# A change to a kernel

A Trainium2 kernel in Tile. Each change is traced through the code before it is run; then its result is given, and at the end why.

## The inputs

From the reference program:

~~~python
D_MODEL = 1024
BATCH = 1
SEQ = 512
DEPTH = 2
NUM_META = 16
MIX_WIDTH = D_MODEL
ATTN_HEADS = D_MODEL // 256
QK_NOPE_DIM = 128
QK_ROPE_DIM = 64
V_HEAD_DIM = 128
Q_LORA_RANK = 3 * D_MODEL // 8
KV_LORA_RANK = D_MODEL // 4
ATTN_WIDTH = ATTN_HEADS * V_HEAD_DIM
ATTN_SCALE = 1.0 / math.sqrt(QK_NOPE_DIM + QK_ROPE_DIM)
ROPE_THETA = 10000.0
Q_BLOCK = 128
SSM_WIDTH = MIX_WIDTH - ATTN_WIDTH
SSM_GROUP = 16
SSM_GROUPS = SSM_WIDTH // SSM_GROUP
SSM_STATE = 64
SSM_CHUNK = 128
DT_MIN = 0.001
DT_MAX = 0.1
IN_WIDTH = Q_LORA_RANK + KV_LORA_RANK + QK_ROPE_DIM + SSM_WIDTH
FFN_HIDDEN = -(-8 * D_MODEL // (3 * 256)) * 256
RMS_EPS = 1e-6
kernel_name = "hymba_mla_s5_hybrid_block"
~~~

The reference program's inputs, by name, type and shape:

~~~text
x: float32 [1, 512, 1024]
meta_tokens: float32 [16, 1024]
norm_mix_g: float32 [2, 1024]
w_in: float32 [2, 1024, 1216]
q_norm_g: float32 [2, 384]
w_uq: float32 [2, 384, 768]
kv_norm_g: float32 [2, 256]
w_ukv: float32 [2, 256, 1024]
ssm_a_re: float32 [2, 32, 64]
ssm_a_im: float32 [2, 32, 64]
ssm_log_dt: float32 [2, 32]
ssm_b_re: float32 [2, 32, 64, 16]
ssm_b_im: float32 [2, 32, 64, 16]
ssm_c_re: float32 [2, 32, 16, 64]
ssm_c_im: float32 [2, 32, 16, 64]
ssm_d: float32 [2, 512]
w_glu: float32 [2, 512, 512]
attn_out_g: float32 [2, 512]
ssm_out_g: float32 [2, 512]
w_o: float32 [2, 1024, 1024]
norm_ffn_g: float32 [2, 1024]
w_gate: float32 [2, 1024, 2816]
w_up: float32 [2, 1024, 2816]
w_down: float32 [2, 2816, 1024]
final_norm_g: float32 [1024]
~~~

## The kernel

This version passes the check below.

~~~python
import math
from contextlib import ExitStack
import numpy as np
import concourse.bass as bass
import concourse.tile as tile
from concourse import mybir
from concourse._compat import with_exitstack
F32 = mybir.dt.float32
F32R = mybir.dt.float32r
BF16 = mybir.dt.bfloat16
I32 = mybir.dt.int32
AF = mybir.ActivationFunctionType
ALU = mybir.AluOpType
AX = mybir.AxisListType
D = 1024
SEQ = 512
DEPTH = 2
NM = 16
L = SEQ + NM
HALF = L // 2
NH = 4
G = 32
HC = 16
CT = 8
PAIRS = 15
SINGLES = 5
NC = L // CT
FFN = 2816
NHT = FFN // 128
EPS = 1e-6
SCALE = 1.0 / math.sqrt(192.0)
FFN_PHASES = (7, 7, 8)
WEAVE = ((4, 2, 2), (1, 1, 1))
MAGIC = 12582912.0
GLU_FIRST = (1, 1)
WIN = ([0, 1, 2, 3, 4, 5, 6, 7, 8, 9], [4, 5, 0, 7, 8, 9, 6, 1, 2, 3])
BUFS = (2, 4, 4, 4)
RAW, VB, WB = 3, 5, 2
SCALED = (1, 3, 5)
LATER = (150, 300)
ON = dict(sq="P", pn="S", klo="V", qlo="V", tab="VV", X="V", C="P", ptlo="V", vlo="V", rv="V", fv="V", rot="VP", rot2="VP", sub="P",
          gelu="V", amlo="P", split="V", wmix="P", small="V", ropem="V")
WC = 1024
SW = 528
TW = 72
MW = 1024 + 8 * TW
GAIN = {}
_c = 0
for _n, _k in (("mix", 8), ("q", 3), ("kv", 2), ("attn", 4), ("ssm", 4), ("ffn", 8), ("d", 4)):
    GAIN[_n] = (_c, _k)
    _c += _k
GAINS_L = _c
GAINS = GAINS_L * DEPTH + 8
@with_exitstack
def trunk(ctx: ExitStack, tc: tile.TileContext, A, out, dbg=None):
    nc = tc.nc
    dbg = dbg or {}
    def pool(name, bufs=1, **kw):
        return ctx.enter_context(tc.tile_pool(name=name, bufs=bufs, **kw))
    cp, wp, pp = pool("cp"), pool("wp", 2), pool("pp", PAIRS)
    sp, np_ = pool("sp", SINGLES), pool("np", 8)
    ps, ps1 = pool("ps", 2, space=bass.MemoryType.PSUM), pool("ps1", 1, space=bass.MemoryType.PSUM)
    dp = pool("dp", space=bass.MemoryType.DRAM)
    V, S, P, T = nc.vector, nc.scalar, nc.gpsimd, nc.tensor
    E_ = {"V": V, "P": P, "S": S}
    def on(k, i=None):
        v = ON[k]
        return E_[v[i % len(v)] if i is not None else v]
    def pair(name):
        return pp.tile([128, 2, L], F32R, tag="pair", name=name)
    def single(name):
        return sp.tile([128, L], F32, tag="single", name=name)
    scope = {}
    def enter(n):
        leave()
        scope["cm"] = tc.tile_pool(name=f"{n}{len(mats)}", bufs=1)
        scope["p"] = scope["cm"].__enter__()
    def leave():
        if "cm" in scope:
            scope.pop("cm").__exit__(None, None, None)
            scope.clear()
    def side(tag, w, bufs, name=None, dt=F32):
        return scope["p"].tile([128, w], dt, tag=tag, name=name or tag, bufs=bufs)
    def wide(name):
        return sp.tile([128, 1360], F32, tag="wide", name=name, bufs=WB)
    third, turn = {}, [0]
    def psum(attention):
        if third:
            third["cm"].__exit__(None, None, None)
        third["cm"] = tc.tile_pool(name=f"th{turn[0]}", bufs=2 if attention else 1, space=bass.MemoryType.PSUM)
        third["p"], third["att"] = third["cm"].__enter__(), attention
    def acc2(name="acc"):
        turn[0] += 1
        p = third["p"] if turn[0] % 3 == 0 and not third["att"] else ps
        return p.tile([128, 2, 512], F32, tag="acc", name=name)
    def acc1(name):
        return third["p"].tile([128, 512], F32, tag="att", name=name)
    def halves(ap):
        return ap.rearrange("p (a b) -> p a b", a=2)
    def pv(p, w=HALF):
        return p[:, :, 0:w]
    def dump(name, ap):
        if name in dbg:
            nc.sync.dma_start(dbg[name], ap)
    def tt(e, o, a, b, op):
        e.tensor_tensor(out=o, in0=a, in1=b, op=op)
    def mul(e, o, a, b):
        tt(e, o, a, b, ALU.mult)
    psum(False)
    warm = cp.tile([128, 8], F32, name="warm")
    P.memset(warm, 0.0)
    S.activation(warm, warm, AF.Tanh)
    gains = cp.tile([128, GAINS], F32, name="gains")
    nc.scalar.dma_start(gains, A["gains"])
    h = [cp.tile([128, L], F32, name=f"h{k}") for k in range(8)]
    cst = cp.tile([128, 514], F32, name="cst")
    rope = cp.tile([128, 2 * L], F32, name="rope")
    ident, ones = cst[:, 0:128], cst[:, 128:256]
    swap, sneg, spos = cst[:, 384:512], cst[:, 512:513], cst[:, 513:514]
    rcos, rsin = rope[:, 0:L], rope[:, L:2 * L]
    identb = cp.tile([128, 128], BF16, name="identb")
    maskb = cp.tile([128, 128], BF16, name="maskb")
    def constants():
        nc.scalar.dma_start(cst, A["cst"])
        S.copy(identb, ident)
        S.copy(maskb, cst[:, 256:384])
    def gain(l, n, k):
        c, _ = GAIN[n]
        c += l * GAINS_L + k
        return gains[:, c:c + 1]
    def wload(src, lo_on=V):
        n = src.shape[-1]
        raw = wp.tile([128, WC], F32, tag="raw", name="raw", bufs=RAW)
        nc.sync.dma_start(raw[:, :n], src)
        hi = wp.tile([128, WC], F32R, tag="whi", name="whi")
        lo = wp.tile([128, WC], F32R, tag="wlo", name="wlo")
        S.copy(hi[:, :n], raw[:, :n])
        tt(lo_on, lo[:, :n], raw[:, :n], hi[:, :n].bitcast(F32), ALU.subtract)
        return hi, lo
    def product(acc, w, off, xs, cols=(0, L), parts=2):
        c0, hw = cols[0], (cols[1] - cols[0]) // parts
        hi, lo = w
        n = len(xs)
        for k, x in enumerate(xs):
            c = slice(off + k * 128, off + (k + 1) * 128)
            for j, (wt, xi) in enumerate(((hi, 0), (hi, 1), (lo, 0))):
                for a in range(parts):
                    T.matmul(acc[:, a, 0:hw], wt[:, c], x[:, xi, c0 + a * hw:c0 + (a + 1) * hw],
                             start=k == 0 and j == 0, stop=k == n - 1 and j == 2)
    def linear(xs, src, evac, lo_on=V, ms=None, cols=lambda m: (0, L), first=None):
        K = len(xs)
        per = src.shape[-1] // (K * 128)
        late = None
        for c in range(src.shape[0]) if ms is None else ms:
            w, first = first or wload(src[c], lo_on), None
            for i in range(per):
                acc = acc2()
                product(acc, w, i * K * 128, xs, cols(c * per + i))
                if late is not None:
                    evac(*late)
                late = c * per + i, acc
                yield
        evac(*late)
        yield
    def run(g):
        for _ in g:
            pass
    def split(dst, src, scale=None, E=None):
        hi, lo = dst
        if scale is None:
            S.copy(hi, src)
            tt(E or V, lo, src, hi.bitcast(F32), ALU.subtract)
        else:
            S.activation(hi, src, AF.Copy, scale=scale)
            V.scalar_tensor_tensor(out=lo, in0=src, scalar=scale, in1=hi.bitcast(F32), op0=ALU.mult, op1=ALU.subtract)
    class Squares:
        def __init__(self, on=V, cols=(0, L)):
            self.acc, self.on, self.cols = None, on, cols
        def add(self, src, spare=False, cols=None):
            c = slice(*(cols or self.cols))
            t = src if spare else single("sq")
            S.activation(t[:, c], src[:, c], AF.Square)
            self.put(t, c)
        def put(self, t, c=None):
            c = c or slice(*self.cols)
            if self.acc is None:
                self.acc = t
            else:
                tt(self.on, self.acc[:, c], self.acc[:, c], t[:, c], ALU.add)
    def rsqrt(y, t, m):
        V.tensor_single_scalar(out=t.bitcast(I32), in_=m.bitcast(I32), scalar=1, op=ALU.logical_shift_right)
        V.tensor_scalar(out=y.bitcast(I32), in0=t.bitcast(I32), scalar1=-1, scalar2=0x5F3759DF, op0=ALU.mult, op1=ALU.add)
        for _ in range(3):
            mul(V, t, y, y)
            V.scalar_tensor_tensor(out=t, in0=t, scalar=-0.5, in1=m, op0=ALU.mult, op1=ALU.mult)
            V.scalar_tensor_tensor(out=y, in0=t, scalar=1.5, in1=y, op0=ALU.add, op1=ALU.mult)
    def blocks(cols):
        c0, c1 = cols
        return [(c0, c0 + 16)] * ((c1 - c0) % 128 > 0) + [(c, c + 128) for c in range(c0 + (c1 - c0) % 128, c1, 128)]
    def rnorm(squares, n, eps=EPS, cols=None, tag="norm", times=None):
        bl, sq, r = blocks(cols or squares.cols), squares.acc, sp.tile([128, L], F32, tag="nr", name="nr", bufs=3)
        k = len(bl)
        w = np_.tile([128, 15], F32, tag="nw", name="nw", bufs=3)
        m, t, y = (w[:, i * 5:i * 5 + k] for i in range(3))
        acc = ps1.tile([128, 512], F32, tag=tag, name="nacc")
        for i, (a, b) in enumerate(bl):
            T.matmul(acc[:, i:i + 1], sq[:, a:a + 128], ones[:, 0:1], start=True, stop=True)
        V.tensor_scalar(out=m, in0=acc[:, 0:k], scalar1=1.0 / n, scalar2=eps, op0=ALU.mult, op1=ALU.add)
        rsqrt(y, t, m)
        if times is not None:
            V.tensor_scalar(out=y, in0=y, scalar1=times, scalar2=None, op0=ALU.mult)
        for js in (range(0, k - 2), range(k - 2, k)):
            if not js:
                continue
            p = ps1.tile([128, 512], F32, tag=tag, name="nrb")
            c0, c1 = bl[js[0]][0], bl[js[-1]][1]
            for j in js:
                a, b = bl[j]
                d = np_.tile([128, 128], F32, tag="diag", name="diag", bufs=2)
                d = d[0:b - a, 0:b - a]
                e = y[0:b - a, j:j + 1]
                if j % 2:
                    V.tensor_scalar(out=d, in0=ident[0:b - a, 0:b - a], scalar1=e, scalar2=None, op0=ALU.mult)
                else:
                    S.activation(d, ident[0:b - a, 0:b - a], AF.Copy, scale=e)
                T.matmul(p[:, a - c0:b - c0], ones[0:b - a, :], d, start=True, stop=True)
            if js[0]:
                V.tensor_copy(r[:, c0:c1], p[:, 0:c1 - c0])
            else:
                S.copy(r[:, c0:c1], p[:, 0:c1 - c0])
        return r, y
    NL = G
    prm, mats = {}, {}
    def small(name):
        return side("small", NL, 24, name)
    def prep_small(l):
        E = on("small")
        raw = side("ssmp", 3 * NL, 1)
        nc.scalar.dma_start(raw, A["ssmp"][l])
        lr, li, ldt = small("lr"), raw[:, NL:2 * NL], raw[:, 2 * NL:3 * NL]
        E.tensor_scalar(out=lr, in0=raw[:, 0:NL], scalar1=-1e-4, scalar2=None, op0=ALU.min)
        def rnd(o, x, c):
            E.tensor_scalar(out=o, in0=x, scalar1=c, scalar2=MAGIC, op0=ALU.mult, op1=ALU.add)
            E.tensor_scalar(out=o, in0=o, scalar1=-MAGIC, scalar2=None, op0=ALU.add)
        def stt(o, a, s, b, op0, op1):
            E.scalar_tensor_tensor(out=o, in0=a, scalar=s, in1=b, op0=op0, op1=op1)
        def exp(o, x):
            n, r, s = small("n"), small("r"), small("s")
            xc = small("xc")
            E.tensor_scalar(out=xc, in0=x, scalar1=-87.0, scalar2=88.0, op0=ALU.max, op1=ALU.min)
            rnd(n, xc, 1.4426950408889634)
            stt(r, n, -0.693359375, xc, ALU.mult, ALU.add)
            stt(r, n, 2.12194440e-4, r, ALU.mult, ALU.add)
            E.tensor_scalar(out=s, in0=r, scalar1=1.0 / 5040, scalar2=None, op0=ALU.mult)
            for c in (1.0 / 720, 1.0 / 120, 1.0 / 24, 1.0 / 6, 0.5, 1.0):
                stt(s, s, c, r, ALU.add, ALU.mult)
            e = side("int", NL, 2, "e", I32)
            E.tensor_scalar(out=n, in0=n, scalar1=127.0, scalar2=None, op0=ALU.add)
            V.tensor_copy(e, n)
            V.tensor_single_scalar(out=e, in_=e, scalar=23, op=ALU.logical_shift_left)
            stt(o, s, 1.0, e.bitcast(F32), ALU.add, ALU.mult)
        dt, mag, x, th = small("dt"), small("mag"), small("x"), small("th")
        exp(dt, ldt)
        yield
        mul(E, x, lr, dt)
        exp(mag, x)
        yield
        mul(E, th, li, dt)
        k, r, z, s, c = (small(n) for n in ("k", "r", "z", "s", "c"))
        rnd(k, th, 2.0 / math.pi)
        stt(r, k, -1.5703125, th, ALU.mult, ALU.add)
        stt(r, k, -4.837512969970703125e-4, r, ALU.mult, ALU.add)
        stt(r, k, -7.54978995489188216e-8, r, ALU.mult, ALU.add)
        mul(E, z, r, r)
        E.tensor_scalar(out=s, in0=z, scalar1=-1.9515295891e-4, scalar2=None, op0=ALU.mult)
        for v in (8.3321608736e-3, -1.6666654611e-1):
            stt(s, s, v, z, ALU.add, ALU.mult)
        stt(s, s, 1.0, r, ALU.add, ALU.mult)
        E.tensor_scalar(out=c, in0=z, scalar1=2.443315711809948e-5, scalar2=None, op0=ALU.mult)
        for v in (-1.388731625493765e-3, 4.166664568298827e-2, -0.5):
            stt(c, c, v, z, ALU.add, ALU.mult)
        E.tensor_scalar(out=c, in0=c, scalar1=1.0, scalar2=None, op0=ALU.add)
        yield
        m, am, b = small("m"), small("am"), small("b")
        rnd(m, k, 0.25)
        stt(m, m, -4.0, k, ALU.mult, ALU.add)
        stt(am, m, -1.0, m, ALU.mult, ALU.max)
        E.tensor_scalar(out=b, in0=am, scalar1=-1.0, scalar2=2.0, op0=ALU.mult, op1=ALU.add)
        mul(E, b, b, m)
        E.tensor_scalar(out=am, in0=am, scalar1=-1.0, scalar2=1.0, op0=ALU.mult, op1=ALU.add)
        cs, sn, t = small("cs"), small("sn"), small("t")
        mul(E, cs, am, c)
        mul(E, t, b, s)
        tt(E, cs, cs, t, ALU.subtract)
        mul(E, sn, am, s)
        mul(E, t, b, c)
        tt(E, sn, sn, t, ALU.add)
        yield
        pw = side("pw", 18 * NL, 1)
        pr, pi = (x.rearrange("p (t g) -> p t g", t=9) for x in (pw[:, 0:9 * NL], pw[:, 9 * NL:18 * NL]))
        E.memset(pr[:, 0], 1.0)
        E.memset(pi[:, 0], 0.0)
        mul(E, pr[:, 1], mag, cs)
        mul(E, pi[:, 1], mag, sn)
        tq = side("tq", 4 * NL, 1)
        tq = tq.rearrange("p (t g) -> p t g", t=4)
        def cmul(re, im, d, n, a0, br, bi):
            br, bi = (x.unsqueeze(1).to_broadcast([128, n, NL]) for x in (br, bi))
            t1 = tq[:, 0:n]
            dr, di, ar, ai = re[:, d:d + n], im[:, d:d + n], re[:, a0:a0 + n], im[:, a0:a0 + n]
            mul(E, dr, ar, br)
            mul(E, t1, ai, bi)
            tt(E, dr, dr, t1, ALU.subtract)
            mul(E, di, ar, bi)
            mul(E, t1, ai, br)
            tt(E, di, di, t1, ALU.add)
        cmul(pr, pi, 2, 1, 1, pr[:, 1], pi[:, 1])
        cmul(pr, pi, 3, 2, 1, pr[:, 2], pi[:, 2])
        cmul(pr, pi, 5, 4, 1, pr[:, 4], pi[:, 4])
        yield
        nr, den, u = small("nr"), small("den"), small("u")
        CR, CI = small("CR"), small("CI")
        ni = pi[:, 1]
        E.tensor_scalar(out=nr, in0=pr[:, 1], scalar1=-1.0, scalar2=None, op0=ALU.add)
        mul(E, den, lr, lr)
        mul(E, u, li, li)
        tt(E, den, den, u, ALU.add)
        V.reciprocal(out=den, in_=den)
        mul(E, CR, nr, lr)
        mul(E, u, ni, li)
        tt(E, CR, CR, u, ALU.add)
        mul(E, CR, CR, den)
        mul(E, CI, ni, lr)
        mul(E, u, nr, li)
        tt(E, CI, CI, u, ALU.subtract)
        mul(E, CI, CI, den)
        cc = side("cc", 3 * NL, 1)
        CRk, CIn, CIp = (cc[:, i * NL:(i + 1) * NL] for i in range(3))
        V.tensor_copy(CRk, CR)
        E.tensor_scalar(out=CIn, in0=CI, scalar1=sneg, scalar2=None, op0=ALU.mult)
        E.tensor_scalar(out=CIp, in0=CI, scalar1=spos, scalar2=None, op0=ALU.mult)
        pf = side("pf", 16 * NL, 1)
        prr, pir = (x.rearrange("p (t g) -> p t g", t=8) for x in (pf[:, 0:8 * NL], pf[:, 8 * NL:16 * NL]))
        for j in range(8):
            S.copy(prr[:, j], pr[:, 7 - j])
            S.activation(pir[:, j], pi[:, 7 - j], AF.Copy, scale=sneg)
        S.activation(pr, pr, AF.Copy, scale=spos)
        S.activation(pi, pi, AF.Copy, scale=-1.0)
        yield
        mag8 = cp.tile([128, NL], F32, tag="mag8", name="mag8", bufs=DEPTH)
        mul(E, mag8, mag, mag)
        mul(E, mag8, mag8, mag8)
        mul(E, mag8, mag8, mag8)
        def square(dr, di, ar, ai):
            q = small("q")
            mul(E, q, ai, ai)
            mul(E, dr, ar, ar)
            tt(E, dr, dr, q, ALU.subtract)
            stt(di, ar, 2.0, ai, ALU.mult, ALU.mult)
        def power2(a, n):
            for i in range(n):
                b2 = small("e0"), small("e1")
                square(*b2, *a)
                a = b2
            return a
        lo_ = side("el", 16 * NL, 1)
        hi_ = side("eh", 18 * NL, 1)
        lo = [x.rearrange("p (t g) -> p t g", t=8) for x in (lo_[:, 0:8 * NL], lo_[:, 8 * NL:16 * NL])]
        hi = [x.rearrange("p (t g) -> p t g", t=9) for x in (hi_[:, 0:9 * NL], hi_[:, 9 * NL:18 * NL])]
        a = power2((cs, sn), 3)
        E.tensor_scalar(out=a[1], in0=a[1], scalar1=sneg, scalar2=None, op0=ALU.mult)
        for x, n in ((lo, 3), (hi, 4)):
            E.memset(x[0][:, 0], 1.0)
            E.memset(x[1][:, 0], 0.0)
            for i in range(n):
                w = 1 << i
                if w > 1 or i == 0:
                    V.tensor_copy(x[0][:, w], a[0])
                    V.tensor_copy(x[1][:, w], a[1])
                if w > 1 and w < 8:
                    cmul(x[0], x[1], w + 1, w - 1, 1, *a)
                a = power2(a, 1) if not (n == 4 and i == 3) else a
            yield
        prm["mag8", l] = mag8
        prm.update(prr=prr, pir=pir, CR=CRk, CIn=CIn, CIp=CIp, prs=pr, pim=pi, lo=lo, hi=hi)
    def prep_tables(l, q, ea, eb):
        gs = slice(q * 8, q * 8 + 8)
        def big(ap, ax, n):
            return ap[:, :, gs].rearrange("p t g -> p g t").unsqueeze(ax).to_broadcast([128, 8, 9, 8])
        hi = [big(x, 3, 9) for x in prm["hi"]]
        lo = [big(x, 2, 8) for x in prm["lo"]]
        v = lambda ap: ap.rearrange("p (g a b) -> p g a b", g=8, b=8)
        dst = [dp.tile([128, MW], F32, name=f"mat{l}_{q * 2 + i}") for i in range(2)]
        for x in (0, 1):
            E = ea if ea is eb else on('tab', x)
            t, c = (side("tab", 8 * TW, BUFS[3], n) for n in ("tab", "tabt"))
            mul(E, v(t), hi[0], lo[x])
            mul(E, v(c), hi[1], lo[1 - x])
            tt(E, t, t, c, ALU.add if x else ALU.subtract)
            for i in range(2):
                nc.sync.dma_start(dst[i][:, 1024 + x * 4 * TW:1024 + (x + 1) * 4 * TW], t[:, i * 4 * TW:(i + 1) * 4 * TW])
            yield
        for i in range(2):
            mats[l, q * 2 + i] = dst[i]
    def prep_mats(l, u, ea, eb):
        g0 = u * 4
        gs = slice(g0, g0 + 4)
        raw = side("bc", 448, BUFS[0])
        nc.scalar.dma_start(raw[:, 0:256], A["ssmbc"][l, u])
        b1, b2, c1, c2 = (raw[:, i * 64:(i + 1) * 64].rearrange("p (g h) -> p g h", g=4) for i in range(4))
        def bh(ap):
            return ap[:, gs].unsqueeze(2).to_broadcast([128, 4, HC])
        bb1, bb2, t = (raw[:, i * 64:(i + 1) * 64].rearrange("p (g h) -> p g h", g=4) for i in (4, 5, 6))
        for o, x, y, ci in ((bb1, b1, b2, "CIn"), (bb2, b2, b1, "CIp")):
            mul(ea, o, x, bh(prm["CR"]))
            mul(ea, t, y, bh(prm[ci]))
            tt(ea, o, o, t, ALU.add)
        yield
        def power(E, dst, tmp, x1, x2, p1, p2, n):
            def bt(ap):
                return ap.unsqueeze(2).to_broadcast([128, 4, n, HC])
            def bp(ap):
                return ap[:, :, gs].rearrange("p t g -> p g t").unsqueeze(3).to_broadcast([128, 4, n, HC])
            mul(E, dst, bt(x1), bp(p1))
            mul(E, tmp, bt(x2), bp(p2))
            tt(E, dst, dst, tmp, ALU.add)
        v4 = lambda ap: ap.rearrange("p (g t h) -> p g t h", g=4, h=HC)
        X, tmp = side("X", 512, BUFS[1]), side("X", 512, BUFS[1], "Xt")
        power(ea if ea is eb else on('X', u), v4(X), v4(tmp), bb1, bb2, prm["prr"], prm["pir"], 8)
        pt = ps1.tile([128, 512], F32, tag="one", name="pt")
        for g in range(4):
            T.transpose(pt[:, g * 128:(g + 1) * 128], X[:, g * 128:(g + 1) * 128], ident)
        XT = tmp
        S.copy(XT, pt)
        nc.sync.dma_start(mats[l, u][:, 0:512], XT)
        yield
        C, tmp = side("C", 576, BUFS[2]), side("C", 576, BUFS[2], "Ct")
        power(eb if ea is eb else on('C', u), v4(C), v4(tmp), c1, c2, prm["prs"], prm["pim"], 9)
        nc.sync.dma_start(mats[l, u][:, 512:1024].rearrange("p (g w) -> p g w", g=4),
                          C.rearrange("p (g w) -> p g w", g=4)[:, :, 16:144])
        pk = ps1.tile([128, 512], F32, tag="one", name="pk")
        for g in range(4):
            T.matmul(pk[0:16, g * 128:(g + 1) * 128], bb1[:, g, :], C[:, g * 144:g * 144 + 128], start=True, stop=True)
        i = u % 2
        if u == 0:
            prm["K"] = side("K", 8 * 256, 1)[0:16].rearrange("p (g w) -> p g w", w=256)
            P.memset(prm["K"][:, :, 0:128], 0.0)
        K = prm["K"]
        S.copy(K[:, i * 4:i * 4 + 4, 128:256], pk[0:16].rearrange("p (g w) -> p g w", g=4))
        yield
        if i == 1:
            dst = dp.tile([128, 8 * 128], F32, name=f"k{l}_{u}")
            for j in range(8):
                nc.sync.dma_start(dst[j * 16:(j + 1) * 16].rearrange("p (g w) -> p g w", w=128), K[:, :, 128 - 16 * j:256 - 16 * j])
            for j in range(2):
                mats["k", l, u - 1 + j] = dst[:, j * 512:(j + 1) * 512]
            yield
    def prep(l, ea, eb):
        yield from prep_small(l)
        for q in range(4):
            yield from prep_quarter(l, q, ea, eb)
    def prep_quarter(l, q, ea, eb):
        yield from prep_tables(l, q, ea, eb)
        for u in range(2):
            yield from prep_mats(l, q * 2 + u, ea, eb)
    class Normed:
        def __init__(self, l, n, cols=(0, L)):
            self.l, self.n, self.xs, self.r = l, n, [], None
            self.sq = Squares(cols=cols)
        def add(self, k, square=True):
            if self.n is not None:
                x = pair("x")
                c = slice(*self.sq.cols)
                split((x[:, 0, c], x[:, 1, c]), h[k][:, c], gain(self.l, self.n, k))
                self.xs.append(x)
            if square:
                self.sq.add(h[k])
        def R(self):
            if self.r is None:
                self.r = rnorm(self.sq, D)[0]
            return self.r
    gc = lambda ap: ap.rearrange("p (g c) -> p g c", c=NC)
    def ssm_states(l, u, ud):
        q, hf = divmod(u, 2)
        U = side("U", HALF, 3)
        nc.sync.dma_start(gc(U), ud[q].rearrange("j (h g) c -> (j h) g c", h=HC)[:, hf * 4:hf * 4 + 4, :])
        mat = side("mat", MW, 2)
        nc.sync.dma_start(mat, mats[l, u])
        xt, c8, tab = mat[:, 0:512], mat[:, 512:1024], mat[:, 1024:MW]
        ct, st = (tab[:, x * 4 * TW:(x + 1) * 4 * TW].rearrange("p (g c) -> p g c", c=TW)[:, :, 0:NC] for x in range(2))
        va = ps1.tile([128, 512], F32, tag="one", name="va")
        for i in range(4):
            T.matmul(va[:, i * NC:(i + 1) * NC], xt[:, i * 128:(i + 1) * 128], U[:, i * NC:(i + 1) * NC], start=True, stop=True)
        va = gc(va[:, 0:HALF])
        yield
        v, t = side("v", HALF, 3), side("v", HALF, 3, "vt")
        for b in (0, 64):
            o = 64 - b
            mul(V, gc(t)[o:o + 64], va[b:b + 64], st[b:b + 64])
        mul(V, gc(v), va, ct)
        tt(V, v, v, t, ALU.add)
        sv = side("S", HALF, 3)
        z, s3 = gc(t), gc(sv)
        for i in range(4):
            g = u * 4 + i
            m8 = prm["mag8", l][:, g:g + 1].to_broadcast([128, NC])
            V.tensor_tensor_scan(z[:, i], m8, gc(v)[:, i], 0.0, ALU.mult, ALU.add)
        yield
        for b in (0, 64):
            o = 64 - b
            mul(on('rot', u), gc(v)[o:o + 64], z[b:b + 64], st[b:b + 64])
        mul(on('rot2', u), ct, z, ct)
        P.memset(s3[:, :, 0:1], 0.0)
        tt(on('sub', u), s3[:, :, 1:NC], ct[:, :, 0:NC - 1], gc(v)[:, :, 0:NC - 1], ALU.subtract)
        yield
        return U, sv, c8
    def ssm_out(l, u, U, sv, c8, yd):
        q, hf = divmod(u, 2)
        s = 2 if l == DEPTH - 1 else 0
        n = NC - s
        mt = side("mt", 512, 2)
        mt3 = mt.rearrange("p (g w) -> p g w", g=4)
        nc.sync.dma_start(mt, mats["k", l, u])
        ya = ps1.tile([128, 512], F32, tag="one", name="ya")
        for i in range(4):
            o, c = slice(i * n, (i + 1) * n), slice(i * NC + s, (i + 1) * NC)
            T.matmul(ya[:, o], mt3[:, i, :], U[:, c], start=True, stop=False)
            T.matmul(ya[:, o], c8[:, i * 128:(i + 1) * 128], sv[:, c], start=False, stop=True)
        ys = side("ys", HALF, 1)
        S.copy(ys[:, 0:4 * n], ya[:, 0:4 * n])
        nc.sync.dma_start(yd[q].rearrange("j (h g) c -> (j h) g c", h=HC)[:, hf * 4:hf * 4 + 4, :],
                          ys[:, 0:4 * n].rearrange("p (g c) -> p g c", c=n))
        yield
    def ssm_gelu(l, q, ud, yd, G2):
        s = 2 if l == DEPTH - 1 else 0
        n = CT * (NC - s)
        y, t = side("y", L, 1)[:, 0:n], side("u2", L, 4)[:, 0:n]
        nc.sync.dma_start(y.rearrange("p (j c) -> p j c", j=CT), yd[q].rearrange("j p c -> p j c"))
        nc.sync.dma_start(t.rearrange("p (j c) -> p j c", j=CT), ud[q].rearrange("j p c -> p j c")[:, :, s:NC])
        V.scalar_tensor_tensor(out=y, in0=t, scalar=gain(l, "d", q), in1=y, op0=ALU.mult, op1=ALU.add)
        S.activation(t, y, AF.Square)
        S.activation(t, t, AF.Copy, scale=0.044715, bias=1.0)
        mul(on('gelu'), t, t, y)
        S.activation(t, t, AF.Tanh, scale=math.sqrt(2.0 / math.pi))
        V.scalar_tensor_tensor(out=t, in0=t, scalar=1.0, in1=y, op0=ALU.add, op1=ALU.mult)
        G2.append(t)
        if n == L:
            dump(f"g{l}_{q}", t)
        yield
    def ssm(l, ud, yd, G2):
        st = {}
        def states(u):
            st[u] = yield from ssm_states(l, u, ud)
        for i in range(10):
            gens = []
            if i < 8:
                gens.append(states(i))
            if 1 <= i <= 8:
                gens.append(ssm_out(l, i - 1, *st.pop(i - 1), yd))
            if i >= 3 and i % 2 == 1:
                gens.append(ssm_gelu(l, (i - 3) // 2, ud, yd, G2))
            while gens:
                for g in list(gens):
                    if next(g, gens) is gens:
                        gens.remove(g)
                    yield
    def fgain(k):
        return gains[:, GAINS_L * DEPTH + k:GAINS_L * DEPTH + k + 1]
    def final(c, norm):
        r, _ = rnorm(norm.sq, D, cols=c, tag="norm" if c[0] == NM else "one")
        r = r[:, c[0]:c[1]]
        for k in range(0, 8, 2):
            o = pair("o")[:, :, 0:HALF - 8].bitcast(F32)
            for i in range(2):
                hv = h[k + i][:, c[0]:c[1]]
                if k + i in SCALED:
                    mul(P, o[:, i], hv, r)
                else:
                    V.scalar_tensor_tensor(out=o[:, i], in0=hv, scalar=fgain(k + i), in1=r, op0=ALU.mult, op1=ALU.mult)
            (nc.scalar if k % 4 else nc.sync).dma_start(out[:, k:k + 2, c[0] - NM:c[1] - NM], o)
    def layer(l, nin, nout, nxt):
        R = nin.R
        c0 = NM if l == DEPTH - 1 else 0
        W, hw = L - c0, (L - c0) // 2
        nat, own = (c0, L), slice(c0, L)
        cq, ckv = [None] * 3, [None] * 2
        kr = pair("kr")
        sqq, sqkv = Squares(on('sq'), nat), Squares(on('sq'))
        def rope_to(dst, src, c):
            E, w = on("ropem"), (L - c.start) // 2
            acc, sw = acc2("swp"), single("sw")
            for a in range(2):
                T.matmul(acc[:, a, 0:w], swap, src[:, c.start + a * w:c.start + (a + 1) * w], start=True, stop=True)
            tt(V, halves(sw[:, c]), pv(acc, w), halves(rsin[:, c]), ALU.mult)
            mul(E, src[:, c], src[:, c], rcos[:, c])
            tt(E, src[:, c], src[:, c], sw[:, c], ALU.add)
            split((dst[:, 0, c], dst[:, 1, c]), src[:, c], E=E)
        ud = [dp.tile([CT, 128, NC], F32, name=f"ud{l}_{q}") for q in range(4)]
        yd = [dp.tile([CT, 128, W // CT], F32, name=f"yd{l}_{q}") for q in range(4)]
        Rn = {}
        def factors():
            for n, sq, cnt, k in (("kv", sqkv, 256, ckv), ("q", sqq, 384, cq)):
                if n not in Rn and None not in k:
                    Rn[n] = rnorm(sq, cnt, times=SCALE if n == "q" else None)
        def ev_in(m, acc):
            factors()
            if m < 4:
                u = single("u")
                perm = "p a (c j) -> p a c j"
                tt(V, u.rearrange("p (j a c) -> p a c j", a=2, j=CT), pv(acc).rearrange(perm, j=CT),
                   halves(R()).rearrange(perm, j=CT), ALU.mult)
                nc.sync.dma_start(ud[m].rearrange("j p c -> p j c"), u.rearrange("p (j c) -> p j c", j=CT))
                dump(f"u{l}_{m}", u)
                return
            t = single("z")
            c = slice(0, L) if m < 7 else own
            tt(V, halves(t[:, c]), pv(acc, (L - c.start) // 2), halves(R()[:, c]), ALU.mult)
            if m == 6:
                rope_to(kr, t, c)
                return
            if m < 6:
                i, xs2, sq, g = m - 4, ckv, sqkv, "kv"
            else:
                i, xs2, sq, g = m - 7, cq, sqq, "q"
            x = pair("c" + g)
            split((x[:, 0, c], x[:, 1, c]), t[:, c], gain(l, g, i))
            sq.add(t, True)
            xs2[i] = x
        def step(g, n=1):
            for _ in range(n):
                p = tc.cur_priority
                tc.cur_priority = p + LATER[l]
                next(g, None)
                tc.cur_priority -= LATER[l]
        ra, rb, rc = WEAVE[l]
        first = prep(0, V, P) if l == 0 else iter(())
        att_cm = tc.tile_pool(name=f"att{l}", bufs=1)
        att = att_cm.__enter__()
        if l == 0:
            enter("prep")
        for m, _ in enumerate(linear(nin.xs, A["w_in"][l], ev_in, P, WIN[l], lambda m: (0, L) if m < 7 else nat, w0 if l == 0 else None)):
            if m == 0:
                nin.R()
            step(first, ra)
        G2 = []
        def chain():
            yield from first
            enter("side")
            scope["ssm"] = True
            yield from ssm(l, ud, yd, G2)
        sd = chain()
        psum(True)
        factors()
        (Rkv, rv), (Rq, _) = Rn["kv"], Rn["q"]
        tt0 = [0, 16, 144, 272, 400]
        kn, qn, qr = [None] * 4, [None] * 4, [None] * 2
        def ev_k(m, acc):
            t = single("z")
            tt(V, halves(t), pv(acc), halves(Rkv), ALU.mult)
            kn[m] = pair("k")
            split((kn[m][:, 0], kn[m][:, 1]), t, E=on('klo'))
        def ev_q(m, acc):
            t = single("z")
            tt(V, halves(t[:, own]), pv(acc, hw), halves(Rq[:, own]), ALU.mult)
            x = pair("q")
            if m % 3 == 2:
                rope_to(x, t, own)
                qr[m // 3] = x
            else:
                split((x[:, 0, own], x[:, 1, own]), t[:, own], E=on('qlo'))
                qn[m // 3 * 2 + m % 3] = x
        vs = {}
        def values_of(hp):
            wv = wload(A["w_uv"][l, hp], P)
            for i in range(5):
                n = 16 if i == 0 else 128
                pvv = acc1("pvv")[:, 0:256]
                for k in range(2):
                    for j, (xi, wt) in enumerate(((0, wv[0]), (0, wv[1]), (1, wv[0]))):
                        T.matmul(pvv, ckv[k][:, xi, tt0[i]:tt0[i] + 128], wt[:, k * 256:(k + 1) * 256],
                                 start=k == 0 and j == 0, stop=k == 1 and j == 2)
                x = att.tile([128, 2, 256], F32R, tag="v", name="v", bufs=VB)
                split((x[0:n, 0], x[0:n, 1]), pvv[0:n], rv[0:n, i:i + 1])
                vs[hp, i] = x
                yield
        def qkv(hp):
            yield from linear(ckv, A["w_uk"][l], ev_k, P, (hp,))
            yield from linear(cq, A["w_uq"][l], ev_q, P, range(hp * 3, hp * 3 + 3), lambda m: nat)
        am, sqa = [], Squares(P, nat)
        ends = [16, 144, 272, 400, 528]
        first_q = 1 if c0 else 0
        def scores(hd, Ps):
            rows = slice(64 * (hd % 2), 64 * (hd % 2) + 64)
            Pw, off = wide("P"), 0
            for i in range(first_q, 5):
                n, w = (16 if i == 0 else 128), ends[i]
                acc = acc2("sc") if i == 4 else acc1("sc").unsqueeze(1)
                spans = [(0, 0, max(256, w))] if i < 4 else [(0, 0, HALF), (1, HALF, HALF)]
                qs = slice(tt0[i], tt0[i] + 128)
                for a, s0, sn in spans:
                    o, ks = acc[:, a, 0:sn], slice(s0, s0 + sn)
                    for j, (qi, ki) in enumerate(((0, 0), (0, 1), (1, 0))):
                        T.matmul(o, qn[hd][:, qi, qs], kn[hd][:, ki, ks], start=j == 0, stop=False)
                        T.matmul(o, qr[hd // 2][rows, qi, qs], kr[rows, ki, ks], start=False,
                                 stop=j == 2 and i == 4 and a == 0)
                dg = acc[:, 0, 0:16] if i == 0 else acc[:, 0, w - 128:w] if i < 4 else acc[:, 1, 136:264]
                mw = 16 if i == 0 else 128
                T.matmul(dg, identb, maskb[:, 0:mw], start=False, stop=True)
                sv = acc[0:n, 0, 0:w] if i < 4 else acc[0:n, :, 0:HALF]
                Pi = Pw[:, off:off + w]
                off += w
                po = Pi[0:n, 0:w] if i < 4 else halves(Pi)[0:n]
                st3 = np_.tile([128, 4], F32, tag="st", name="st")
                V.tensor_reduce(out=st3[0:n, 1:2], in_=sv, axis=AX.X if i < 4 else AX.XY, op=ALU.max, negate=True)
                S.activation(po, sv, AF.Exp, bias=st3[0:n, 1:2], accum_out=st3[0:n, 2:3])
                V.reciprocal(out=st3[0:n, 3:4], in_=st3[0:n, 2:3])
                if ON["pn"] == "S":
                    S.activation(Pi[0:n, 0:w], Pi[0:n, 0:w], AF.Copy, scale=st3[0:n, 3:4])
                else:
                    on("pn").tensor_scalar(out=Pi[0:n, 0:w], in0=Pi[0:n, 0:w], scalar1=st3[0:n, 3:4], scalar2=None, op0=ALU.mult)
                Ps[i] = Pi
                yield
        def values(hd, Ps):
            tiles = [scope["p"].tile([128, 2, L], F32R, tag="PT", name="PT", bufs=4) for _ in range(4)]
            PT = [tiles[0], tiles[1], tiles[2], tiles[3], tiles[3]]
            base = [0, 0, 128, 0, 384]
            P.memset(tiles[2][:, :, 0:128].bitcast(F32), 0.0)
            P.memset(tiles[3][:, :, 256:384].bitcast(F32), 0.0)
            for j in range(5):
                sn, s0 = (16 if j == 0 else 128), tt0[j]
                x = PT[j]
                b0 = base[j]
                pt = acc2("ptr").rearrange("p a b -> p (a b)") if j == 0 and not c0 else acc1("ptr")
                for i in range(max(j, first_q), 5):
                    n = 16 if i == 0 else 128
                    c = 512 if i == 0 else (i - max(j, 1)) * 128
                    T.transpose(pt[0:sn, c:c + n], Ps[i][0:n, s0:s0 + sn], ident[0:n, 0:n])
                w = (L if not c0 else 512) if j == 0 else 128 * (5 - j)
                split((x[0:sn, 0, b0:b0 + w], x[0:sn, 1, b0:b0 + w]), pt[0:sn, 0:w])
                yield
            acc = acc2("pvo")
            for a in range(2):
                js = range(3) if a == 0 else range(5)
                for j in js:
                    sn = 16 if j == 0 else 128
                    w = 272 if j == 0 and a == 1 and not c0 else 256
                    c = a * 256 - (256 if j == 3 else 0)
                    for z, (vi, pi) in enumerate(((0, 0), (0, 1), (1, 0))):
                        T.matmul(acc[:, a, 0:w], vs[hd // 2, j][0:sn, vi, hd % 2 * 128:hd % 2 * 128 + 128], PT[j][0:sn, pi, c:c + w],
                                 start=j == 0 and z == 0, stop=j == js[-1] and z == 2)
            ao, sq, x = single("ao"), single("sq"), pair("am")
            spans = [(NM, acc[:, :, 0:256])] + ([] if c0 else [(0, acc[:, 1, 256:272])])
            for o, src in spans:
                n = 512 if o else NM
                v = halves if o else (lambda ap: ap)
                S.activation(v(sq[:, o:o + n]), src, AF.Square)
                S.activation(v(ao[:, o:o + n]), src, AF.Copy, scale=gain(l, "attn", hd))
            split((x[:, 0, own], x[:, 1, own]), ao[:, own], E=on("amlo"))
            sqa.put(sq)
            am.append(x)
            yield
        def weave(*gens):
            gens = list(gens)
            while gens:
                for g in list(gens):
                    if next(g, gens) is gens:
                        gens.remove(g)
                step(sd, rc)
        Ps = [{} for _ in range(NH)]
        for _ in qkv(0):
            step(sd, rb)
        weave(scores(0, Ps[0]), values_of(0))
        weave(scores(1, Ps[1]), qkv(1))
        while "ssm" not in scope:
            step(sd)
        weave(values(0, Ps[0]))
        weave(scores(2, Ps[2]))
        weave(values(1, Ps[1]))
        weave(scores(3, Ps[3]))
        weave(values_of(1))
        weave(values(2, Ps[2]))
        weave(values(3, Ps[3]))
        while next(sd, sd) is not sd:
            pass
        psum(False)
        sm, sqs = [], Squares(P, (0, W))
        def ev_glu(m, acc):
            th, g2 = (single(x)[:, 0:W] for x in ("gl", "g2"))
            S.activation(halves(th), pv(acc, hw), AF.Tanh, scale=0.25)
            V.scalar_tensor_tensor(out=g2, in0=th, scalar=1.0, in1=G2[m], op0=ALU.add, op1=ALU.mult)
            x = pair("sm")
            split((x[:, 0, 0:W], x[:, 1, 0:W]), g2, gain(l, "ssm", m))
            sqs.add(g2, True)
            sm.append(x)
        Ra = []
        def ev_attn(m, acc):
            if not Ra:
                Ra.append(rnorm(sqa, 512)[0])
            t = single("wo")
            tt(V, halves(t[:, own]), pv(acc, hw), halves(Ra[0][:, own]), ALU.mult)
            tt(P, h[m][:, own], h[m][:, own], t[:, own], ALU.add)
        Rs = []
        def ev_ssm(m, acc):
            if not Rs:
                Rs.append(rnorm(sqs, 512, 16 * EPS)[0][:, 0:W])
            t = single("wo")[:, 0:W]
            tt(V, halves(t), pv(acc, hw), halves(Rs[0]), ALU.mult)
            hv = h[m][:, own].rearrange("p (c j) -> p j c", j=CT)
            tt(V, hv, hv, t.rearrange("p (j c) -> p j c", j=CT), ALU.add)
            nf.add(m)
        nf = Normed(l, "ffn", nat)
        def glu():
            gs = []
            for t in G2:
                gs.append(pair("gs"))
                split((gs[-1][:, 0, 0:W], gs[-1][:, 1, 0:W]), t)
            run(linear(gs, A["w_glu"][l], ev_glu, P, cols=lambda m: (0, W)))
            leave()
            att_cm.__exit__(None, None, None)
        if GLU_FIRST[l]:
            glu()
        run(linear(am, A["w_oa"][l], ev_attn, V, cols=lambda m: nat))
        if not GLU_FIRST[l]:
            glu()
        run(linear(sm, A["w_os"][l], ev_ssm, V, cols=lambda m: (0, W)))
        for k in range(8):
            dump(f"hm{l}_{k}", h[k])
        R2 = []
        def ev_up(i, ga, ua, hid):
            if not R2:
                R2.append(single("R2")[:, own])
                S.activation(R2[0], nf.R()[:, own], AF.Copy, scale=0.5)
            gt = wide("g")
            g, th = gt[:, 0:W], gt[:, L:L + W]
            tt(V, halves(g), pv(ga, hw), halves(nf.R()[:, own]), ALU.mult)
            S.activation(th, g, AF.Tanh, scale=0.5)
            V.scalar_tensor_tensor(out=g, in0=th, scalar=1.0, in1=g, op0=ALU.add, op1=ALU.mult)
            tt(V, halves(th), pv(ua, hw), halves(R2[0]), ALU.mult)
            mul(V, g, g, th)
            x = pair("hid")
            split((x[:, 0, own], x[:, 1, own]), g)
            hid.append(x)
        if l + 1 < DEPTH:
            enter("prep")
        t0 = 0
        for ph in FFN_PHASES:
            hid = []
            last = t0 + ph == NHT
            for i in range(t0, t0 + ph):
                wg = wload(A["w_gate"][l, i])
                ga = acc2("ga")
                product(ga, wg, 0, nf.xs, nat)
                nf.R()
                wu = wload(A["w_up"][l, i])
                ua = acc2("ua")
                product(ua, wu, 0, nf.xs, nat)
                ev_up(i, ga, ua, hid)
                step(nxt, 2)
            def down(m):
                return wload(A["w_down"][l, m][:, t0 * 128:(t0 + ph) * 128])
            def add(m, acc, c, a):
                n = (c[1] - c[0]) // a
                hv = h[m][:, c[0]:c[1]].rearrange("p (a b) -> p a b", a=a)
                tt(V, hv, acc[:, 0:a, 0:n], hv, ALU.add)
            ends = last and l == DEPTH - 1
            for m in range(6 if ends else 8):
                w = down(m)
                acc = acc2("da")
                product(acc, w, 0, hid, nat)
                add(m, acc, nat, 2)
                if last:
                    nout.add(m)
                if ends and m in SCALED:
                    S.activation(h[m][:, own], h[m][:, own], AF.Copy, scale=fgain(m))
            if ends:
                ws = [down(m) for m in (6, 7)]
                for c in ((NM, HALF + 8), (HALF + 8, L)):
                    for m in (6, 7):
                        acc = acc2("da")
                        product(acc, ws[m - 6], 0, hid, c, 1)
                        add(m, acc, c, 1)
                        nout.sq.add(h[m], cols=c)
                    final(c, nout)
            t0 += ph
        run(nxt)
        leave()
        for k in range(8):
            dump(f"hf{l}_{k}", h[k])
    norms_in = [Normed(0, "mix"), Normed(1, "mix"), Normed(None, None, (NM, L))]
    nc.sync.dma_start(h[0], A["hT"][:, 0, :])
    w0 = wload(A["w_in"][0, WIN[0][0]], V)
    for k in range(1, 8):
        nc.sync.dma_start(h[k], A["hT"][:, k, :])
    for k in range(8):
        norms_in[0].add(k, False)
        if k == 0:
            constants()
    nc.sync.dma_start(rope, A["rope"])
    tc.cur_priority += 100
    for k in range(8):
        norms_in[0].sq.add(h[k])
    tc.cur_priority -= 100
    for l in range(DEPTH):
        layer(l, norms_in[l], norms_in[l + 1], prep(l + 1, P, P) if l + 1 < DEPTH else iter(()))
    third["cm"].__exit__(None, None, None)
def _tiles(w, per):
    l, k, m = w.shape
    k, m = k // 128, m // 128
    w = w.reshape(l, k, 128, m // per, per, 128).transpose(0, 3, 2, 4, 1, 5)
    return np.ascontiguousarray(w).reshape(l, m // per, 128, per * k * 128)
def _constants():
    cst = np.zeros((128, 514), np.float32)
    cst[:, 0:128] = np.eye(128)
    cst[:, 128:256] = 1.0
    cst[:, 256:384] = np.where(np.arange(128)[None, :] <= np.arange(128)[:, None], 0.0, -1e30)
    cst[:, 384:512] = np.eye(128)[np.arange(128) ^ 32]
    cst[:, 512] = np.where(np.arange(128) < 64, -1.0, 1.0)
    cst[:, 513] = -cst[:, 512]
    inv = (1.0 / (np.float32(10000.0) ** (np.arange(0, 64, 2, dtype=np.float32) / np.float32(64)))).astype(np.float32)
    ang = np.arange(L, dtype=np.float32)[:, None] * inv[None, :]
    c, s = np.cos(ang).T, np.sin(ang).T
    rope = np.concatenate([np.concatenate([c, c, c, c]), np.concatenate([-s, s, -s, s])], axis=1).astype(np.float32)
    return cst, np.ascontiguousarray(rope)
def _layout(i):
    perm = np.arange(512).reshape(4, 8, 16).transpose(0, 2, 1).reshape(-1)
    a = {}
    h0 = np.concatenate([i["meta_tokens"], i["x"][0]], axis=0)
    a["hT"] = np.ascontiguousarray(h0.T.reshape(8, 128, L).transpose(1, 0, 2))
    w = i["w_in"]
    kr = w[:, :, 640:704]
    cols = np.concatenate([w[:, :, 704:][:, :, perm], w[:, :, 384:640], kr, kr, w[:, :, 0:384]], axis=2)
    a["w_in"] = _tiles(cols, 1)
    q = i["w_uq"].reshape(DEPTH, 384, 4, 192)
    cols = np.concatenate(
        [q[:, :, g:g + 2, c:c + n].reshape(DEPTH, 384, 2 * n) for g in (0, 2) for c, n in ((0, 128), (128, 64))], axis=2)
    a["w_uq"] = _tiles(cols, 1)
    kv = i["w_ukv"].reshape(DEPTH, 256, 4, 256)
    a["w_uk"] = _tiles(np.ascontiguousarray(kv[..., :128]).reshape(DEPTH, 256, 512), 2)
    v = kv[..., 128:].reshape(DEPTH, 2, 128, 2, 256)
    a["w_uv"] = v.transpose(0, 3, 2, 1, 4).reshape(DEPTH, 2, 128, 512)
    a["w_glu"] = _tiles(i["w_glu"][:, perm][:, :, perm], 2)
    a["w_oa"] = _tiles(i["w_o"][:, :512], 2)
    a["w_os"] = _tiles(i["w_o"][:, 512:][:, perm], 2)
    a["w_gate"] = _tiles(i["w_gate"], 1)
    a["w_up"] = _tiles(i["w_up"], 1)
    a["w_down"] = _tiles(i["w_down"], 1)
    def col(v, k):
        return v.reshape(k, 128).T
    g = []
    for l in range(DEPTH):
        g += [col(i["norm_mix_g"][l], 8), col(i["q_norm_g"][l], 3), col(i["kv_norm_g"][l], 2), col(i["attn_out_g"][l], 4),
              col(i["ssm_out_g"][l][perm], 4), col(i["norm_ffn_g"][l], 8), col(i["ssm_d"][l][perm], 4)]
    g.append(col(i["final_norm_g"], 8))
    a["gains"] = np.concatenate(g, axis=1)
    re, im = (np.concatenate([x, x], axis=2).transpose(0, 2, 1) for x in (i["ssm_a_re"], i["ssm_a_im"]))
    dt = np.broadcast_to(i["ssm_log_dt"][:, None, :], (DEPTH, 128, G))
    a["ssmp"] = np.concatenate([re, im, dt], axis=2)
    def gph(x):
        return x.transpose(0, 2, 1, 3).reshape(DEPTH, 64, 8, 64).transpose(0, 2, 1, 3)
    br, bi = gph(i["ssm_b_re"]), gph(i["ssm_b_im"])
    cr, ci = gph(i["ssm_c_re"].transpose(0, 1, 3, 2)), gph(i["ssm_c_im"].transpose(0, 1, 3, 2))
    top = np.concatenate([br, bi, cr, ci], axis=3)
    bot = np.concatenate([bi, br, ci, cr], axis=3)
    a["ssmbc"] = np.concatenate([top, bot], axis=2)
    a["cst"], a["rope"] = _constants()
    return {k: np.ascontiguousarray(v) for k, v in a.items()}
def build(arrays, debug=()):
    import concourse.bacc as bacc
    nc = bacc.Bacc("TRN2", target_bir_lowering=False, num_devices=1)
    A = {k: nc.dram_tensor(k, v.shape, mybir.dt.from_np(v.dtype), kind="ExternalInput").ap() for k, v in arrays.items()}
    out = nc.dram_tensor("out", [128, 8, SEQ], F32, kind="ExternalOutput").ap()
    dbg = {n: nc.dram_tensor("dbg_" + n, [128, L], F32, kind="ExternalOutput").ap() for n in debug}
    with tile.TileContext(nc, schedule_with_timeline_sim=True) as tc:
        trunk(tc, A, out, dbg)
    return nc
def kernel(**inputs):
    from concourse.bass_utils import run_bass_kernel_spmd
    arrays = _layout({k: np.asarray(v) for k, v in inputs.items()})
    nc = build(arrays)
    r = run_bass_kernel_spmd(nc, [arrays], core_ids=[0])
    o = r.results[0]["out"]
    return np.ascontiguousarray(o.transpose(2, 1, 0)).reshape(1, SEQ, D)
~~~

## The check

Each version is built for the chip and then run in the instruction-level simulator with its race detector on. The run must end, and the outputs must be finite and agree with the reference within bounds. A version can fail by a data race, a semaphore race, a deadlock, NaN or inf, wrong values, a read of memory that it has not written, or a refusal by the build. The simulator fills memory that was never written with NaN and refuses most reads of bytes that still belong to an earlier tile. Tile gives a tile its slot at its first write; tiles of one tag take their slots in the order in which the code first writes them, while other ready work may be reordered; a deadlock over slots is found when the kernel is built.

## Change 1, to the kernel above

~~~diff
--- before.py
+++ after.py
@@ -32,7 +32,9 @@
 FFN_PHASES = (7, 7, 8)
 WEAVE = ((4, 2, 2), (1, 1, 1))
 MAGIC = 12582912.0
-GLU_FIRST = (1, 1)
+OS_FIRST = (1, 1)
+FILL = (2, 2)
+EARLY = 1
 WIN = ([0, 1, 2, 3, 4, 5, 6, 7, 8, 9], [4, 5, 0, 7, 8, 9, 6, 1, 2, 3])
 BUFS = (2, 4, 4, 4)
 RAW, VB, WB = 3, 5, 2
@@ -638,10 +640,6 @@
         att = att_cm.__enter__()
         if l == 0:
             enter("prep")
-        for m, _ in enumerate(linear(nin.xs, A["w_in"][l], ev_in, P, WIN[l], lambda m: (0, L) if m < 7 else nat, w0 if l == 0 else None)):
-            if m == 0:
-                nin.R()
-            step(first, ra)
         G2 = []
         def chain():
             yield from first
@@ -649,6 +647,13 @@
             scope["ssm"] = True
             yield from ssm(l, ud, yd, G2)
         sd = chain()
+        for m, _ in enumerate(linear(nin.xs, A["w_in"][l], ev_in, P, WIN[l], lambda m: (0, L) if m < 7 else nat, w0 if l == 0 else None)):
+            if m == 0:
+                nin.R()
+            if l == 0:
+                step(first, ra)
+            elif m >= EARLY:
+                step(sd, ra)
         psum(True)
         factors()
         (Rkv, rv), (Rq, _) = Rn["kv"], Rn["q"]
@@ -766,23 +771,6 @@
                     if next(g, gens) is gens:
                         gens.remove(g)
                 step(sd, rc)
-        Ps = [{} for _ in range(NH)]
-        for _ in qkv(0):
-            step(sd, rb)
-        weave(scores(0, Ps[0]), values_of(0))
-        weave(scores(1, Ps[1]), qkv(1))
-        while "ssm" not in scope:
-            step(sd)
-        weave(values(0, Ps[0]))
-        weave(scores(2, Ps[2]))
-        weave(values(1, Ps[1]))
-        weave(scores(3, Ps[3]))
-        weave(values_of(1))
-        weave(values(2, Ps[2]))
-        weave(values(3, Ps[3]))
-        while next(sd, sd) is not sd:
-            pass
-        psum(False)
         sm, sqs = [], Squares(P, (0, W))
         def ev_glu(m, acc):
             th, g2 = (single(x)[:, 0:W] for x in ("gl", "g2"))
@@ -798,7 +786,9 @@
                 Ra.append(rnorm(sqa, 512)[0])
             t = single("wo")
             tt(V, halves(t[:, own]), pv(acc, hw), halves(Ra[0][:, own]), ALU.mult)
-            tt(P, h[m][:, own], h[m][:, own], t[:, own], ALU.add)
+            tt(V if OS_FIRST[l] else P, h[m][:, own], h[m][:, own], t[:, own], ALU.add)
+            if OS_FIRST[l]:
+                nf.add(m)
         Rs = []
         def ev_ssm(m, acc):
             if not Rs:
@@ -806,23 +796,48 @@
             t = single("wo")[:, 0:W]
             tt(V, halves(t), pv(acc, hw), halves(Rs[0]), ALU.mult)
             hv = h[m][:, own].rearrange("p (c j) -> p j c", j=CT)
-            tt(V, hv, hv, t.rearrange("p (j c) -> p j c", j=CT), ALU.add)
-            nf.add(m)
+            tt(P if OS_FIRST[l] else V, hv, hv, t.rearrange("p (j c) -> p j c", j=CT), ALU.add)
+            if not OS_FIRST[l]:
+                nf.add(m)
         nf = Normed(l, "ffn", nat)
         def glu():
+            while next(sd, sd) is not sd:
+                pass
             gs = []
             for t in G2:
                 gs.append(pair("gs"))
                 split((gs[-1][:, 0, 0:W], gs[-1][:, 1, 0:W]), t)
-            run(linear(gs, A["w_glu"][l], ev_glu, P, cols=lambda m: (0, W)))
-            leave()
-            att_cm.__exit__(None, None, None)
-        if GLU_FIRST[l]:
-            glu()
-        run(linear(am, A["w_oa"][l], ev_attn, V, cols=lambda m: nat))
-        if not GLU_FIRST[l]:
-            glu()
-        run(linear(sm, A["w_os"][l], ev_ssm, V, cols=lambda m: (0, W)))
+            yield from linear(gs, A["w_glu"][l], ev_glu, P, cols=lambda m: (0, W))
+        def share(ssm):
+            xs, src, ev, cols = (sm, "w_os", ev_ssm, (0, W)) if ssm else (am, "w_oa", ev_attn, nat)
+            yield from linear(xs, A[src][l], ev, V, cols=lambda m: cols)
+        def dense():
+            yield from glu()
+            yield from share(OS_FIRST[l])
+        Ps = [{} for _ in range(NH)]
+        for _ in qkv(0):
+            step(sd, rb)
+        weave(scores(0, Ps[0]), values_of(0))
+        weave(scores(1, Ps[1]), qkv(1))
+        while "ssm" not in scope:
+            step(sd)
+        weave(values(0, Ps[0]))
+        weave(scores(2, Ps[2]))
+        weave(values(1, Ps[1]))
+        weave(scores(3, Ps[3]))
+        weave(values_of(1))
+        dn = dense()
+        for hd in (2, 3):
+            for _ in values(hd, Ps[hd]):
+                step(sd, rc)
+                if hd >= FILL[l]:
+                    next(dn, None)
+        run(sd)
+        psum(False)
+        run(dn)
+        leave()
+        att_cm.__exit__(None, None, None)
+        run(share(not OS_FIRST[l]))
         for k in range(8):
             dump(f"hm{l}_{k}", h[k])
         R2 = []
~~~

### Trace

1. The diff, hunk by hunk.
 - Constants: `GLU_FIRST` goes; `OS_FIRST = (1, 1)`, `FILL = (2, 2)` and `EARLY = 1` arrive.
 - The `w_in` loop moves below `sd = chain()`. Layer 0 still steps `first`; layer 1 steps `sd` when `m >= EARLY`. This touches the `side` pool, DRAM tiles `ud`, `yd` and `mats`, and PSUM tag `one`.
 - The attention weave block moves below the definitions of `ev_glu`, `ev_attn`, `ev_ssm` and `glu`.
 - `ev_attn` adds into `h[m]` on V and calls `nf.add(m)`; `ev_ssm` adds on P without `nf.add`.
 - `glu` becomes a generator that first drains `sd`; `share` and `dense` are new.
 - `values(2)` and `values(3)` run in a loop that also advances `dn`. Then come `psum(False)`, `leave()`, the exit of `att_cm`, and the attention share. Among the tags touched: `single`, `pair`, `acc`, `norm`.

2. `ev_ssm` on P: the operands are `hv`, a view of `h[m]`, and `t`, both SBUF float32 and both [128, 8, W/8]. The PSUM accumulator is read only by the V multiply into `t`. The Trainium skill's page on PSUM forbids GpSimd any PSUM operand, and this add has none. The V add in `ev_attn` likewise has two SBUF inputs starting at partition 0. Legal.

3. Is `nf.add` called after both shares have reached `h[m]`? `dense` runs `glu`, then `share(1)`, whose `xs` is `sm` and whose source is `w_os`. `run(dn)` finishes it. Only then does `run(share(not OS_FIRST[l]))` run `am` with `w_oa`, adding and calling `nf.add(m)` for m = 0 to 7. Each `h[m]` therefore holds both parts before its split and its square. `linear` computes `K = len(xs)` at its first `next`, after `glu` has ended with its final `evac(*late)`, so `sm` has 4 entries. That order holds.

4. Pairs, 15 slots: after `scores(3)` and `values_of(1)` the q, k and ckv pairs have had their last reads. The interleaved part needs 4 `gs`, 4 `sm` and up to 4 `am`, which is 12. The attention share needs 4 `am` plus 8 `x`, again 12. Both fit.

5. Singles, 5 slots: `sqa.acc` and `sqs.acc` are held together across the interleaving. The remaining three serve `ao` and `sq`, or `th` and `g2`; each pair is consumed within its own evacuation, without a later single. `Squares.add(..., True)` squares `g2` in place after its split, so no extra single is taken. No slot cycle appears.

6. PSUM: `ps` has 2 x 2 banks, `ps1` has `norm` and `one` at 1 bank each, and the attention pool has 2 banks, which makes 8. During `values`, `linear` leaves one late accumulator unread. `pvo` takes the other slot and is read by the two activations before the yield. Evacuating the late one needs nothing produced by the next product, so the scheduler can issue it to free a slot.

7. `glu` drains `sd` at its first `next`, inside `values(2)`. `step(sd, rc)` has returned by then, so the generator is not re-entered. All four `G2` tiles exist before `for t in G2`. `leave()` now follows `run(dn)`, after the last read of `G2` and `PT`, and the side pool closes before `att`, the reverse of their opening. This is consistent.

8. Now the early start in layer 1. For l = 1, `first` is `iter(())`, so `chain()` at its first `next` goes straight to `enter("side")` and `ssm(...)`. In trip i = 0, `gens` is `[states(0)]`, and `next(g, gens)` enters `ssm_states(1, 0, ud)`. Its first action, with q = 0, is `nc.sync.dma_start(gc(U), ud[q]...[:, 0:4, :])`. The question is whether `ud[0]` has been written by then.

9. The only writer of `ud` is `ev_in` for m < 4: `nc.sync.dma_start(ud[m]...)`. `WIN[1]` is `[4, 5, 0, 7, 8, 9, 6, 1, 2, 3]`. In `linear`, `per` is 1 for `w_in`, and a trip does the product, evacuates the previous `late`, then yields. By hand:
 - yield 0: product of 4, no evacuation; the loop calls `nin.R()`, and 0 >= 1 is false.
 - yield 1: product of 5, evacuation of 4, which writes `ckv[0]`. Then 1 >= `EARLY` is true and `step(sd, ra)` runs with `ra = WEAVE[1][0] = 1`. The load of `ud[0]` is issued here.
 - yield 2: product of 0, evacuation of 5.
 - yield 3: product of 7, evacuation of 0, the first write of `ud[0]`.
 The load of `ud[0]` thus comes two trips ahead of its first writer in code order.

10. Could the scheduler move the write in front of the load? Dependencies come from the access history in traced order. At yield 1 `ud[0]` has no write in that history, so the later store is at most a write after that read, which would keep it behind. `LATER[1] = 300` lowers the priority of the stepped instructions but makes no data dependency. Layer 0 cannot supply the bytes either: `ud` is allocated afresh per layer as `ud1_0`, while layer 0 used `ud0_0`. Nor is there a slot: a tile gets one at its first write, and this one has had none.

11. The other input of the early stage is sound. `mats[1, 0]` and `prm["mag8", 1]` were made by `prep(1, P, P)`, finished by `run(nxt)` at the end of layer 0. In the middle, `states(1)` also needs `ud[0]` and starts after it. In the last trip, yield 9, the product of 3 follows the write of `ud[2]`, and with one step per trip those loads are not reached early. The fault is confined to the first unit, but it occurs on every build: its transfer fills `U` with unwritten data, and `va` multiplies it at once.

12. Weighing: the reordered shares, slots, banks and pool exits close. The load of `ud1_0` at yield 1, ahead of its first store at yield 3, is fixed by the code order and independent of the schedule. If it got past the read check it would carry NaN onward, but the unwritten read itself comes first. The forecast is a failure by a read of memory that was never written.

Verdict before the run: it reads memory that it has not written, or goes out of bounds (chance of passing: 3 in 100).

### Result

The version produced NaN or inf.

~~~text
NonfiniteError: ud1_0_8214 has 33792 nan elements, 100%
~~~

## Trying a fix

Steps 8 to 10 found it: `ud1_0` is layer 1's `ud[0]`, and 33792 = 128 x 4 x 66 is the half that unit 0 loads into `U`. `EARLY = 1` set it off; stepping must start at yield 3, after the store.

~~~diff
--- before.py
+++ after.py
@@ -35,5 +35,5 @@
 OS_FIRST = (1, 1)
 FILL = (2, 2)
-EARLY = 1
+EARLY = 3
 WIN = ([0, 1, 2, 3, 4, 5, 6, 7, 8, 9], [4, 5, 0, 7, 8, 9, 6, 1, 2, 3])
 BUFS = (2, 4, 4, 4)
~~~

At yield 3 the store of `ud[0]` precedes the step. Yields 3 to 10 give eight steps: four for `states(0)`, four within the next trip, all reading `ud[0]` alone. `ud[1]` is first loaded at step 11, inside `qkv(0)`, after every store. The early start and reordered shares remain. The main risk is a hidden fault in the interleaved `dense`; its counts of pairs, singles and PSUM banks close, so that weighs little. Chance of passing: 88 in 100.

The patched version passed the check.

The pass confirms that a start at yield 3 cures the fault, on the schedule that was built; the patched version was not run on a chip. It gives up two steps of the early start and keeps the rest of the change. "stepping must start at yield 3" is too strict: with the printed `WIN[1]`, yield 3 is the earliest safe start, and a later one keeps the order too. No second place needs mending.

## Why change 1 failed

The deciding rule, a producer traced before its reader, comes from the code: a later store cannot supply an earlier read. In the original kernel, `sd` was created and stepped only after the whole `w_in` loop, so every block of `ud` had been stored by then. A chip (not run) would load whatever bytes that DRAM held, so nothing would make the values right there.

The trace in hindsight. The forecast was right in its cause, though the check reported the unwritten bytes as NaN. Steps 8 to 10 decided it, and their trip counts hold. Step 11 is false where it says "In the last trip, yield 9, the product of 3 follows the write of `ud[2]`": the product of 3 comes first, `ud[2]` is evacuated after it in the same trip, and the last yield is 10, after block 3. Its conclusion stands: with `EARLY = 1` ten steps run in the loop, `states(1)` loads `ud[0]` on the fifth (m = 5), and `states(2)` starts only after the loop. Step 10's "Nor is there a slot" is not borne out: the build accepted the load, and the run read NaN from `ud1_0` itself. Step 5's list of singles leaves out the `wo` of `ev_ssm`, which `dn` reaches while `values(3)` runs; by then `rnorm` has read `sqs.acc`, and each `wo` is used up within its own evacuation. Step 6 is complete only for layer 1: in layer 0 the `ptr` of `j == 0` takes an `acc` slot as well, and four activations read `pvo`. Each of these is read before its yield, so the conclusions of steps 5 and 6 stand. The failing version had been built before it ran, and a deadlock over slots is found in the build, so the finding of steps 4 to 6 that no slot cycle arises is borne out for it. The patched version passed with `OS_FIRST` and `FILL` as the change set them, which bears out the conclusions of steps 2, 3 and 7 on the reordered shares.

To carry over. When a consumer generator is started inside its producer's loop, list the loop's block order, add the one-trip lag of the evacuation, and confirm for each consumer step that the block which it loads has been stored before that step.
